# A change to a kernel

A Trainium2 kernel in raw Bass for eight cores. Each change is traced through the code before it is run; then its result is given, and at the end why.

## The inputs

From the reference program:

~~~python
D_MODEL = 1024
BATCH = 8
SEQ = 2048
DEPTH = 1
DEC_BATCH = 128
DEC_SEQ = 8
PAST_LEN = 16384
PAGE_SIZE = 128
D_A = D_MODEL
D_B = D_MODEL
K_A = 3
K_B = 31
PLE_DIM = 256
EPS = 1e-6
LN_EPS = 1e-5
SPLITS = [D_A, 2 * D_A, 3 * D_A, 4 * D_A,
          4 * D_A + D_B, 4 * D_A + 2 * D_B, 4 * D_A + 3 * D_B,
          4 * D_A + 3 * D_B + D_MODEL]
D_IN = 4 * D_A + 3 * D_B + 2 * D_MODEL
kernel_name = "hybrid_shortconv_conformer_conv_decoder_step"
def setup_inputs(seed: int = 0) -> dict:
    key = jax.random.key(seed)
    ks = jax.random.split(key, 24)
    f32 = jnp.float32
    def nrm(k, shape, scale):
        return jax.random.normal(k, shape, f32) * scale
    return {
        "x_prompt": nrm(ks[0], (BATCH, SEQ, D_MODEL), 1.0),
        "x_sample": nrm(ks[1], (DEC_BATCH, DEC_SEQ, D_MODEL), 1.0),
        "state_conv_a": nrm(ks[2], (DEPTH, DEC_BATCH, K_A - 1, D_A), 1.0),
        "state_conv_b": nrm(ks[3], (DEPTH, DEC_BATCH, K_B - 1, D_B), 0.5),
        "p_prompt": nrm(ks[4], (DEPTH, BATCH, SEQ, PLE_DIM), 1.0),
        "p_sample": nrm(ks[5], (DEPTH, DEC_BATCH, DEC_SEQ, PLE_DIM), 1.0),
        "g_mix": 1.0 + nrm(ks[6], (DEPTH, D_MODEL), 0.02),
        "w_in": nrm(ks[7], (DEPTH, D_MODEL, D_IN), D_MODEL ** -0.5),
        "w_conv_a": nrm(ks[8], (DEPTH, K_A, D_A), K_A ** -0.5),
        "w_out_a": nrm(ks[9], (DEPTH, D_A, D_MODEL), D_A ** -0.5),
        "w_conv_b": nrm(ks[10], (DEPTH, K_B, D_B), K_B ** -0.5),
        "b_conv_b": nrm(ks[11], (DEPTH, D_B), 0.02),
        "ln_g": 1.0 + nrm(ks[12], (DEPTH, D_B), 0.02),
        "ln_b": nrm(ks[13], (DEPTH, D_B), 0.02),
        "w_out_b": nrm(ks[14], (DEPTH, D_B, D_MODEL), D_B ** -0.5),
        "w_o": nrm(ks[15], (DEPTH, D_MODEL, D_MODEL), D_MODEL ** -0.5),
        "w_pe": nrm(ks[16], (DEPTH, PLE_DIM, D_MODEL), PLE_DIM ** -0.5),
        "g_ple": 1.0 + nrm(ks[17], (DEPTH, D_MODEL), 0.02),
        "w_pg": nrm(ks[18], (DEPTH, D_MODEL, D_MODEL), D_MODEL ** -0.5),
        "g_final": 1.0 + nrm(ks[19], (D_MODEL,), 0.02),
    }
~~~

## The kernel

This version passes the check below. Parts that the changes do not touch are left out, as marked.

~~~python
import contextlib
import numpy as np
import concourse.bass as bass
import concourse.mybir as mybir
from concourse.bass_utils import run_bass_kernel_spmd
F32 = mybir.dt.float32
BF16 = mybir.dt.bfloat16
AF = mybir.ActivationFunctionType
ALU = mybir.AluOpType
D = 1024
NCH = 8
EPS = 1e-6
LN_EPS = 1e-5
NTOK = 2176
NTB = 1152
V_GMIX, V_GPLE, V_BCONV, V_BCONVS, V_LNG, V_LNB = 0, 8, 16, 24, 32, 40
V_WCA = 48
V_MA, V_MB = 72, 73
NV = 74
# ... lines 20 to 23 left out
NP = 512
# ... lines 25 to 37 left out
class Sched:
# ... lines 39 to 45 left out
    def add(self, eng, fn, reads=(), writes=(), dma=None):
        idx = len(self.ops)
        chan = eng if dma is None else ("dma", dma)
        writes = list(writes)
# ... lines 50 to 77 left out
        self.ops.append(dict(eng=eng, chan=chan, fn=fn, deps=keep, dma=dma, seq=seq,
                             signal=dma is not None))
# ... lines 80 to 82 left out
    def emit(self, final_wait_eng="sp"):
# ... lines 84 to 94 left out
        with contextlib.ExitStack() as st:
# ... lines 96 to 106 left out
            def run(engname, e):
                waited = {}
                for o in ops:
# ... lines 110 to 123 left out
                    if o["signal"]:
                        ins.then_inc(sems[o["chan"]], 16 if o["dma"] is not None else 1)
# ... lines 126 to 130 left out
            def _(e):
                run("pe", e)
            @block.scalar
            def _(e):
                run("act", e)
            @block.vector
            def _(e):
                run("dve", e)
            @block.gpsimd
            def _(e):
                run("pool", e)
            @block.sync
            def _(e):
# ... lines 144 to 147 left out
    def add(self, eng, fn, reads=(), writes=(), dma=None):
        return 0
def build_program():
# ... lines 151 to 176 left out
    lnd = [nc.dram_tensor(f"lnd{i}", [2, 2 * NP * b["wb"] // b["pb"]], F32).ap() for i, b in enumerate(BLOCKS)]
    wpgd = nc.dram_tensor("wpgd", [NCH, 128, D], BF16).ap()
    vsd = nc.dram_tensor("vsd", [NCH, 2, 128, WS], BF16).ap()
    with contextlib.ExitStack() as st:
        def sb(name, shape, dt):
            return st.enter_context(nc.sbuf_tensor("t_" + name, shape, dt))
        idb = sb("idb", [128, 128], BF16)
        onesf = sb("onesf", [128, 128], F32)
        vecs = sb("vecs", [128, NV], F32)
# ... lines 186 to 188 left out
        hista = sb("hista", [128, NCH, 32], F32)
        halo_s = sb("halo_s", [128, NCH, 2], F32)
        uT = sb("uT", [128, NCH, NTB], BF16)
# ... lines 192 to 194 left out
        NRING = 14
# ... lines 196 to 202 left out
        wpg_t = regb[:, 2 * D + 2 * NTB:(NCH + 2) * D + 2 * NTB].rearrange("p (k m) -> p k m", m=D)
# ... lines 204 to 210 left out
        gmix = vta.bitcast(F32)[:, 0:D]
        vt = [t[:, :, HV:WP] for t in vtf]
        vts = [vta[:, 4 * WP + 2 * WS * i:4 * WP + 2 * WS * (i + 1)].rearrange("p (s w) -> p s w", s=2)
               for i in range(2)]
        wdif = [[vta[:, 1536 * i + 512 * q:1536 * i + 512 * q + 512] for q in range(3)] for i in range(2)]
        sexts = sb("sexts", [128, 2, 80], F32)[:]
        NXS = 4
        xsa = sb("xs", [128, NXS * D], F32)
        xs = [xsa[:, D * i:D * i + D] for i in range(NXS)]
        SEXT0 = 6 * D
        mis = sb("mis", [128, SEXT0 + 4 * (1 + NP)], BF16)
        xn, xb = [[mis[:, 2 * D * q + D * i:2 * D * q + D * i + D] for i in range(2)] for q in range(2)]
        u2Ts = [mis[:, 4 * D + D * i:4 * D + D * i + D].rearrange("p (k t) -> p k t", t=128) for i in range(2)]
# ... lines 224 to 230 stand in the diff
        msq = sb("msq", [128, 64], F32)
        rsd = sb("rsd", [128, 64], F32)
        TW = 6 * D
        tmp = sb("tmp", [128, TW], F32)
        junk = tmp.bitcast(BF16)[:, 2 * TW - D:2 * TW]
        accs = sb("accs", [128, NTB], F32)
        accq = sb("accq", [128, NTB], F32)
        tas = [reg[:, NTB * i:NTB * (i + 1)] for i in range(NTA)] + [accs, accq]
        tan = [f"ta{i}" for i in range(NTA)] + ["accs", "accq"]
        vkeeps = [sb(f"vkeep{i}", [128, 2, 64], F32)[:] for i in range(3)]
        skeep = sb("skeep", [128, NCH, 34], F32)
        ps = st.enter_context(nc.psum_tensor("ps", [128, 8, 512], F32))
        psb = ps.bitcast(BF16)
        spans = {}
        def span(nm, region, a, b):
            spans.setdefault(nm, []).append((region, a, b))
        for i in range(NTA):
            span(f"ta{i}", "reg", 4 * NTB * i, 4 * NTB * (i + 1))
        for i in range(2):
            for q in range(8):
                span(f"R{i}_{q}", f"reg", 2 * RP * i, 2 * RP * (i + 1))
                span(f"Rs{i}_{q}", f"reg", 4 * RP + 2 * RS * i, 4 * RP + 2 * RS * (i + 1))
        for k in range(NCH):
            span(f"wpg{k}", "reg", 4 * D + 4 * NTB + 2 * D * k, 4 * D + 4 * NTB + 2 * D * (k + 1))
# ... lines 255 to 259 left out
        for k in range(NCH):
# ... lines 261 to 264 left out
            for u in range(2):
                span(f"ya{k}_{u}", f"y{k}", 0, 1)
            span(f"m{k}", f"y{k}", 0, 1)
            if k == 0:
                span("fz", "y0", 0, 1)
        for b in BLOCKS:
            w = 2 * b["wb"]
            for i in range(TW // w):
                span(f"tmp{w}_{i}", "tmp", w * i, w * i + w)
        for i, nm in enumerate(("A0", "A1", "B0", "B1")):
            for k in (2 * i, 2 * i + 1):
                span(nm, f"c{k}", 0, 2048)
        for i in range(2):
            span(f"xn{i}", "mis", 2 * D * i, 2 * D * i + 2 * D)
            span(f"xb{i}", "mis", 4 * D + 2 * D * i, 4 * D + 2 * D * i + 2 * D)
            span(f"u2T{i}", "mis", 8 * D + 2 * D * i, 8 * D + 2 * D * i + 2 * D)
            for h in range(2):
                span(f"xbh{i}{h}", "mis", 4 * D + 2 * D * i + D * h, 4 * D + 2 * D * i + D * h + D)
                span(f"u2h{i}{h}", "mis", 8 * D + 2 * D * i + D * h, 8 * D + 2 * D * i + D * h + D)
        for nm in ("sexth", "sext_0", "sext_1"):
            span(nm, "mis", 2 * SEXT0, 2 * SEXT0 + 8 * (1 + NP))
        for i, b in enumerate(BLOCKS):
            h = NP * b["wb"] // b["pb"]
            for q in range(3):
# ... lines 289 to 295 stand in the diff
            hw = NP * b["wb"] // b["pb"]
            for i in range((NXS * D - XT0) // hw):
                span(f"xt{hw}_{i}", "xsr", 4 * (XT0 + hw * i), 4 * (XT0 + hw * (i + 1)))
            if f"tmp{hw}_0" not in spans:
                for i in range(TW // hw):
                    span(f"tmp{hw}_{i}", "tmp", hw * i, hw * i + hw)
        span("junk", "tmp", TW - D // 2, TW)
        for i in range(2):
            for nm in (f"vt{i}_0", f"vt{i}_1", f"vt{i}z"):
                span(nm, "vt", 0, 8 * WP)
            for nm in (f"vts{i}h", f"vts{i}_0", f"vts{i}_1"):
                span(nm, "vt", 8 * WP + 4 * WS * i, 8 * WP + 4 * WS * (i + 1))
            for q in range(3):
                span(f"wd{i}{q}", "vt", 3072 * i + 1024 * q, 3072 * i + 1024 * q + 1024)
        span("gmix", "vt", 0, 4 * D)
        def meet(a, b):
            return any(r == q and a0 < b1 and b0 < a1 for r, a0, a1 in spans[a] for q, b0, b1 in spans[b])
        def kind(a):
            return a.split("_")[0] if a[:3] == "tmp" else a[:3].rstrip("0123456789_")
        for i in range(2):
            for h in range(2):
                span(f"Ah{i}{h}", f"c{2 * i + h}", 0, 2048)
                span(f"Bh{i}{h}", f"c{4 + 2 * i + h}", 0, 2048)
        alias = {a: [b for b in spans if kind(a) != kind(b) and meet(a, b)] for a in spans}
        def go(S, plan):
# ... lines 321 to 323 left out
            def palloc():
                p = pairs[pair_ctr[0] % len(pairs)]
                pair_ctr[0] += 1
                return 2 * p
            def pres(b):
                return [f"ps{b}", f"ps{b + 1}"]
            tmp_st = dict(k=0, w=0)
            def talloc():
                w = tmp_st["w"]
                k = tmp_st["k"] % (TW // w)
                tmp_st["k"] += 1
                return tmp[:, w * k:w * k + w], f"tmp{w}_{k}"
            BORDER = [7, 0, 1, 2, 3, 4, 5, 6]
            WL = plan or []
# ... lines 338 to 343 left out
            def pump(maxn=4):
                n = 0
                while n < maxn and wst["nl"] < len(WL) and wst["nl"] - NRING < wst["nd"]:
# ... lines 347 to 350 left out
                    src = wsrc(WL[t])
                    S.add("pool", lambda e, k=k, src=src: e.dma_start(out=ring[k][:, :], in_=src),
                          writes=[f"ring{k}"], dma=f"ring{k}")
            def wuse(nm, j, c0=0):
                t = len(used)
                used.append((nm, c0, j))
                if plan:
                    assert WL[t] == (nm, c0, j)
                    if t >= wst["nl"]:
                        pump(NRING)
                    assert t < wst["nl"] and t - NRING < wst["nd"]
                return t
# ... lines 363 to 377 left out
            def rms_stats(src_ap, src_res, half=False, sink=None):
                sap, sres = sink or (junk, "junk")
# ... lines 380 to 395 left out
            def sample_hist(j):
                S.add("pool", lambda e: e.dma_start(
                    out=vts[j % 2][:, :, 0:240], in_=sb_d[128 * j:128 * j + 128, :, :]),
                    writes=[f"vts{j % 2}h"], dma=f"vts{j % 2}")
# ... lines 400 to 458 left out
            def fill(nf):
# ... lines 460 to 462 left out
            def last_weights(nm, ks):
                t, src = {"wo": (wo_t, w_o), "wpe": (wpe_t, w_pe)}[nm]
# ... lines 465 to 520 left out
            def do_block(bi, blk):
                wb, pb = blk["wb"], blk["pb"]
                sw = wb - pb
                nb = NP // pb
                U = nb
# ... lines 526 to 531 left out
                nt = len(tiles)
# ... lines 533 to 541 left out
                def u_res(k, c0):
                    return [f"uT{t}" for t in range(c0 // 128, (c0 + wb + 127) // 128)]
                def pp(b):
                    return ps[:, b:b + 2, 0:wb]
                def rng(t, u):
                    return t[:, uw * u:uw * u + uw]
                def two(t):
                    return t[:, 0:uw].rearrange("p (s n) -> p s n", s=2)
                def proj(k_, u, src=None, res=None):
                    b = palloc()
                    mm8(b, k_, uT if src is None else src, u_res if res is None else res, u)
                    return b
                def pcols(a):
                    return a[:, :, 0:pb]
                def scols(a):
                    return a[:, :, pb:wb]
                def pph(a, u):
                    return a if U == 1 else a[:, u, :].rearrange("p (s n) -> p s n", s=2)
                def use_pairs(*p):
                    pairs[:] = p
                    pair_ctr[0] = 0
                pend_taps, pend_sums, pend_fin = [], [], []
                def flush(work):
                    while work:
                        work.pop(0)()
                def s2_proj(j):
                    kv, kg = wcol(4, j), wcol(5, j)
                    for u in range(U):
                        s2_unit(j, u, kv, kg)
                        if u == U - 1:
                            wdone(2)
                        if pend_taps:
                            pend_taps.pop(0)()
                    s2_out(j)
                def s2_unit(j, u, kv, kg):
# ... lines 577 to 587 stand in the diff
                        reads=pres(bv) + [tgr], writes=[f"vt{v}_{u}"])
                    if sw:
                        S.add("dve", lambda e, bv=bv, tg=tg, u=u: e.scalar_tensor_tensor(
                            out=vts[v][:, u, 240:304].rearrange("p (s n) -> p s n", s=2), in0=scols(two(tg)), scalar=1.0,
                            in1=scols(pp(bv)), op0=ALU.add, op1=ALU.mult),
                            reads=pres(bv) + [tgr], writes=[f"vts{v}_{u}"])
                        S.add("dve", lambda e, bv=bv, tg=tg, u=u: e.scalar_tensor_tensor(
                            out=vkeep[:, u, :].rearrange("p (s n) -> p s n", s=2), in0=scols(two(tg)), scalar=1.0,
                            in1=scols(pp(bv)), op0=ALU.add, op1=ALU.mult),
                            reads=pres(bv) + [tgr], writes=[f"{vn}{u}"])
                    if last:
                        S.add("dve", lambda e, bv=bv, tg=tg: e.scalar_tensor_tensor(
                            out=vkeep[:, :, 0:15], in0=two(tg)[:, :, NP - 15:NP], scalar=1.0,
                            in1=pp(bv)[:, :, NP - 15:NP], op0=ALU.add, op1=ALU.mult),
                            reads=pres(bv) + [tgr], writes=[f"{vn}{u}"])
                def s2_out(j):
                    v, vkeep, vn = j % 2, vkeeps[j % 3], f"vkeep{j % 3}_"
                    vres = [f"vt{v}_{u}" for u in range(U)]
                    kres = [f"{vn}{u}" for u in range(U)]
                    h0 = HV if bi else 0
                    S.add("sp", lambda e: e.dma_start(out=vd[bi][j, :, :, h0:].rearrange("s p w -> p s w"),
# ... lines 609 to 641 left out
                def s2_conv(j):
                    for _ in s2_conv_g(j):
                        pass
# ... lines 645 to 717 left out
                def ln_stats():
# ... lines 719 to 727 left out
                    tm, tv, ts = lt[0][:, 0:w], lt[0][:, w:2 * w], lt[0][:, 2 * w:4 * w]
                    tmr, tvr, tsr = lt[1][0] + "m", lt[1][0], lt[1][1]
# ... lines 730 to 754 left out
                def s3_chunk(j):
                    flush(pend_taps)
                    S.add("pool", lambda e: e.tensor_copy(out=sext[:, :, 0:1], in_=halo_s[:, j, :].unsqueeze(2)),
                          reads=[f"halo_s{j}"], writes=["sexth"])
                    if sw:
                        S.add("pool", lambda e: e.tensor_copy(
                            out=sexts[:, :, 0:16], in_=hista[:, j, :].rearrange("p (s w) -> p s w", s=2)),
                            reads=["hista"], writes=["sextsh"])
                    kh, kc = wcol(2, j), wcol(1, j)
                    for u in range(U):
                        s3_s(u, proj(kh, u), proj(kc, u))
                        if pend_sums:
                            pend_sums.pop(0)()
                    wdone(2)
                    if U == 1 and pend_sums:
                        pend_sums.pop(0)()
                    ts = [s3_taps(j, u) for u in range(U)] if j == NCH - 1 else None
                    kz, kb = wcol(3, j), wcol(0, j)
                    zs = [s3_z(u, proj(kz, u), proj(kb, u)) for u in range(U)]
                    wdone(2)
                    for u in range(U):
                        if ts is None:
                            pend_taps.append(lambda u=u: s3_gate(j, u, s3_taps(j, u), zs[u]))
                        else:
                            s3_gate(j, u, ts[u], zs[u])
# ... lines 780 to 789 stand in the diff
                    t, r = t0 or talloc()
                    t2 = two(t)
                    parts = [("", "h", pcols, sext[:, :, 0:NP], sext[:, :, 1:1 + NP])]
                    if sw:
                        parts.append(("s", "sh", scols, sexts[:, :, 0:64], sexts[:, :, 16:80]))
                    for (q, qh, cols, prev, cur) in parts:
                        rres = [f"sext{q}_{i}" for i in range(U)] + [f"sext{qh}", "vecs"]
                        o, rq = cols(t2), r + q
                        if t0 is None:
                            S.add("dve", lambda e, o=o, prev=prev: e.tensor_scalar(
                                out=o, in0=pph(prev, u), scalar1=wt[0], scalar2=None, op0=ALU.mult),
                                reads=rres, writes=[rq])
                        for p in ((0, 1) if U == 1 else (u,)):
                            src = prev[:, 1, :] if p == 0 else cur[:, 0, :]
                            if U == 1:
                                oo = o[:, p, :]
                            else:
                                oo, src = o, src.rearrange("p (s n) -> p s n", s=2)
                            S.add("dve", lambda e, oo=oo, src=src: e.scalar_tensor_tensor(
                                out=oo, in0=src, scalar=wt[1], in1=oo, op0=ALU.mult, op1=ALU.add),
                                reads=rres + [rq], writes=[rq])
                        S.add("dve", lambda e, o=o, cur=cur: e.scalar_tensor_tensor(
                            out=o, in0=pph(cur, u), scalar=wt[2], in1=o, op0=ALU.mult, op1=ALU.add),
                            reads=rres + [rq], writes=[rq])
                    return t2, r
                def s3_gate(j, u, t, z):
                    t2, r = t
                    S.add("dve", lambda e: e.tensor_tensor(
                        out=yaT[:, j, uw * u:uw * u + uw].rearrange("p (s n) -> p s n", s=2), in0=t2,
                        in1=two(z[0]), op=ALU.mult),
                        reads=[r, r + "s", z[1]], writes=[f"ya{j}_{u}", r, r + "s"])
                def s3_keep(j):
                    sres = [f"sext_{u}" for u in range(U)]
# ... lines 823 to 832 left out
                def s3_s(u, bh, bc):
                    th, thr = talloc()
                    S.add("act", lambda e: e.activation(out=two(th), in_=pp(bh), func=AF.Copy),
                          reads=pres(bh), writes=[thr])
                    S.add("dve", lambda e: e.tensor_tensor(out=pph(sext[:, :, 1:1 + NP], u), in0=pcols(pp(bc)),
                                                           in1=pcols(two(th)), op=ALU.mult),
                          reads=pres(bc) + [thr], writes=[f"sext_{u}"])
                    if sw:
                        S.add("dve", lambda e: e.tensor_tensor(out=pph(sexts[:, :, 16:80], u), in0=scols(pp(bc)),
                                                               in1=scols(two(th)), op=ALU.mult),
                              reads=pres(bc) + [thr], writes=[f"sexts_{u}"])
                def s3_z(u, bz, bb):
                    tz, tzr = talloc()
                    S.add("act", lambda e: e.activation(out=two(tz), in_=pp(bz), func=AF.Silu),
                          reads=pres(bz), writes=[tzr])
                    S.add("dve", lambda e: e.tensor_tensor(out=two(tz), in0=pp(bb), in1=two(tz), op=ALU.mult),
                          reads=pres(bb) + [tzr], writes=[tzr])
                    return tz, tzr
                hf = n
                own = [(tmp[:, hf * i:hf * i + 2 * hf], [f"tmp{hf}_{i}", f"tmp{hf}_{i + 1}"], 0)
                       for i in range(0, TW // hf - 1, 2)]
                ext = [(xsa[:, XT0 + hf * i:XT0 + hf * i + 2 * hf], [f"xt{hf}_{i}", f"xt{hf}_{i + 1}"], 1)
                       for i in range(0, (NXS * D - XT0) // hf - 1, 2)]
                pool = ext + own
                pst = dict(ext=True)
                def tget(stay=None):
                    ok = [i for i, t in enumerate(pool) if not (stay and t[2])]
                    return pool.pop(([i for i in ok if pool[i][2] == (stay is False)] or ok)[0])
                def tput(t):
                    if pst["ext"] or not t[2]:
                        pool.append(t)
                def tu(t, u):
                    return t[0][:, uw * u:uw * u + uw], t[1][u:u + 1] if U == 2 else t[1]
                def th(t, h, s):
# ... lines 867 to 880 stand in the diff
                    ca, cb = c0 if type(c0) is tuple else (c0, c0)
                    ta, tb = wuse("in", ja, ca), wuse("in", jb, cb)
                    ka, kb = ta % NRING, tb % NRING
                    i = gbuf[0] % 2
                    gbuf[0] += 1
                    d = (wdifx if ca != cb else wdif)[i]
                    ra, rb, rd = f"ring{ka}", f"ring{kb}", [f"w{'x' if ca != cb else 'd'}{i}{q}" for q in range(3)]
                    A, B = ring[ka], ring[kb]
                    for o, a, b, rs, w in ((d[0], B[:, 0:512], A[:, 0:512], [ra, rb], rd[0]),
                                           (d[1], B[:, 512:D], d[0], [rb, rd[0]], rd[1]),
                                           (B[:, 0:512], B[:, 512:D], B[:, 0:512], [rb], rb),
                                           (d[2], A[:, 512:D], d[1], [ra, rd[1]], rd[2])):
                        S.add("dve", lambda e, o=o, a=a, b=b: e.tensor_tensor(out=o, in0=a, in1=b, op=ALU.subtract),
                              reads=rs, writes=[w])
                    gw[c0, ja] = (ta, tb, ka, kb, d, rd)
                def ures(lo, hi):
                    return [f"uT{t}" for t in range(lo // 128, (hi + 127) // 128)]
                def g_pair(c0, ja, jb, evac, fill, mid):
                    ga, gb = tget(c0 == 8 or ja == 7), tget(c0 == 8 or jb == 7)
                    g_core((c0, ja), lambda s: th(gb, 1, s),
                           lambda w, h, s, src, sres: evac(*th((ga, gb)[w], h, s), src, sres), fill, mid)
                    return ga, gb
                def g_core(key, last_, evac, fill, mid, order=(1, 0)):
                    ta, tb, ka, kb, d, rd = gw.pop(key)
                    A, B, ra, rb = ring[ka], ring[kb], [f"ring{ka}"], [f"ring{kb}"]
                    X, C, Y = 0, 1, 2
                    def pt(b):
                        return ps[:, b, 0:wb]
                    def sub(s):
                        r1 = ures(wb * s, wb * s + wb)
                        r2 = ures(hf + wb * s, hf + wb * s + wb)
                        def prod(b, w, wr, src, sr, first):
                            for k in range(4):
                                S.add("pe", lambda e, k=k: e.matmul(
                                    pt(b), lhsT=w[:, 128 * k:128 * k + 128], rhs=src(k), start=first and k == 0,
                                    stop=k == 3, skip_group_check=True), reads=wr + sr, writes=[f"ps{b}"])
                        def ut(k0, c0_):
                            return lambda k: uT[:, k0 + k, c0_:c0_ + wb]
                        def su(q):
                            return lambda k: us[q][:, k, wb * s:wb * s + wb]
                        def copy(out, b, w):
                            S.add("act", lambda e: e.activation(out=out, in_=pt(b), func=AF.Copy),
                                  reads=[f"ps{b}"], writes=w)
                        v22, r22 = last_(s)
                        def plus(out, w):
                            S.add("dve", lambda e: e.tensor_tensor(out=out, in0=pt(X), in1=v22, op=ALU.add),
# ... lines 927 to 945 stand in the diff
                        for w in order:
                            evac(w, 1, s, *((v22, []) if w else (pt(C), [f"ps{C}"])))
                        fill()
                    for s in range(U):
                        sub(s)
# ... lines 951 to 1000 stand in the diff
                          reads=sres + ores, writes=ores)
                def halves(t_, src, res, u, b):
                    k_ = t_ % NRING
                    for si in range(2):
                        c0 = uw * u + wb * si
                        for q in range(2):
                            for k in range(4 * q, 4 * q + 4):
                                S.add("pe", lambda e, k=k, si=si, c0=c0: e.matmul(
                                    ps[:, b + si, 0:wb], lhsT=ring[k_][:, 128 * k:128 * k + 128],
                                    rhs=src[:, k, c0:c0 + wb], start=(k == 0), stop=(k == NCH - 1)),
                                    reads=[f"ring{k_}"] + res(k, c0), writes=[f"ps{b + si}"])
                            if (si, q) != (1, 1):
                                yield
                held = {}
                zs = [(j, u) for j in range(NCH) for u in range(U)]
                def cres(j, u):
                    return [f"c{j}_{u}"] if U == 2 else [f"c{j}_0", f"c{j}_1"]
# ... lines 1018 to 1025 left out
                def z_silu(i):
                    if i < len(zs):
                        j, u = zs[i]
                        c, r = rng(cbuf[:, j], u), cres(j, u)
                        S.add("act", lambda e: e.activation(out=c, in_=c, func=AF.Silu,
                                                            scale=vcol(V_LNG, j), bias=vcol(V_LNB, j)),
                              reads=r + ["vecs"], writes=r)
                def z_part(j, u):
# ... lines 1034 to 1036 left out
                    t_ = held["z", j]
# ... lines 1038 to 1060 left out
                tg, tah = {}, {}
                def gate_plain(j):
                    t_ = wuse("in", j, 7)
# ... lines 1064 to 1072 left out
                def gate_gen(j):
                    t_ = wuse("in", j, 7)
                    g = tget(False)
                    b = palloc()
                    yield from halves(t_, uT, u_res, 0, b)
                    o, r = tu(g, 0)
                    S.add("act", lambda e: e.activation(out=two(o), in_=pp(b), func=AF.Tanh, scale=0.5),
                          reads=pres(b), writes=r)
                    wfree(t_)
                    tg["a", j] = g
                def o_part(br, j, u):
                    src, sres = (yaT, "ya") if br == "a" else (cbufb, "yb")
# ... lines 1085 to 1089 left out
                    t_, g = held[br, j], tg[br, j]
# ... lines 1091 to 1150 left out
                def gates(br, c0, ja, jb, *parts, mids=()):
# ... lines 1152 to 1156 left out
                    def mid(end):
                        for _ in range(len(todo) if end else 1):
                            if todo:
                                todo.pop(0)()
# ... lines 1161 to 1201 left out
                def s6_B(ti):
                    sl = ti % 2
                    b = palloc()
                    for h in range(2):
# ... lines 1206 to 1210 left out
                        src = psb[:, b + h, 0:512].rearrange("p (k t) -> p k t", t=128)
# ... lines 1212 to 1217 left out
                def s6_C(ti, split=False):
                    sl = ti % 2
                    be, bg = palloc(), palloc()
                    if ti < nt - 1:
                        be, bg = bg, be
# ... lines 1223 to 1238 left out
                    if split:
                        for h in range(2):
                            S.add("act", lambda e, h=h: e.activation(out=B2[:, h], in_=ps[:, bg + h, :], func=AF.Tanh,
                                                                     scale=rs2_ap),
# ... lines 1243 to 1273 left out
                def s6_last(ti):
# ... lines 1275 to 1279 left out
                    for h in range(2):
                        rb = f"Bh{sl}{h}"
# ... lines 1282 to 1313 left out
                if bi == 0:
# ... lines 1315 to 1364 left out
                    s2_ev(1, 0, 4, 6)
# ... lines 1366 to 1369 left out
                    pump(NRING)
                    sample_hist(0)
                    sample_hist(1)
                    mm(3, 0)
                    wdone(2)
                    s2_ev(0, 1, 0, 2)
                    s2_out(0)
                    mm(3, 1)
                    wdone(2)
                    s2_ev(1, 1, 4, 6)
                    s2_out(1)
                    pair_ctr[0] = 0
                else:
                    use_pairs(3, 0, 1, 2)
                    s2_proj(0)
                    us_make(0)
                    us_make(1)
                    s2_proj(1)
# ... lines 1388 to 1409 stand in the diff
                else:
                    flush(pend_sums)
                    s2_conv(6)
                    c = pair_ctr[0]
                    lru = [pairs[(c + i) % 4] for i in range(4)]
                use_pairs(*lru)
                if not bi:
                    gate_plain(0)
                flush(pend_sums)
                gate_plain(1)
                if not bi:
                    us_make(2)
                g_weights(7, 2, 3)
                use_pairs(*(lru[0:2] if U == 2 else lru[2:3]))
                s2_conv(7)
                pgk = []
                def pg():
                    for _ in range(2):
                        if pgk:
                            pg_mul(pgk.pop(0))
                if not bi:
                    pg_tile(pool.pop([i for i, t in enumerate(pool) if not t[2]][-1]))
# ... lines 1432 to 1543 left out
        S = Sched(nc)
# ... lines 1545 to 1548 left out
def kernel(x_prompt, x_sample, state_conv_a, state_conv_b, p_prompt, p_sample,
# ... lines 1550 to 1556 left out
    vecs = np.zeros((128, NV), np.float32)
# ... lines 1558 to 1593 left out
    cols = np.arange(9 * D)
# ... lines 1595 to 1635 left out
~~~

## The check

Each version is built for the chip and then run in the instruction-level simulator with its race detector on. The run must end, and the outputs must be finite and agree with the reference within bounds. A version can fail by a data race, a semaphore race, a deadlock, NaN or inf, wrong values, a read of memory that it has not written, or a refusal by the build. The simulator fills memory that was never written with NaN and refuses most reads of bytes that still belong to an earlier tile. The race detector takes semaphore waits and drains, with what follows from them, as order. Queue order serves between TensorE's matmuls and transposes, except in the row-tile case below; on another engine it does not order a compute instruction's write after an earlier compute instruction's read, whatever the distance. It also counts as data races, when nothing orders them, two engines on one PSUM bank and 32-partition quadrant, reads included; two matmuls from different row tiles of one tiling mode into one bank and quadrant; and two Pool instructions in which different Q7 cores both read or both write the same 16 partitions, the cores being counted from each operand's start partition. A wait on an engine's compute instruction covers its earlier compute instructions. Most reads of SBUF or PSUM bytes last written under another tensor's name are refused, padding included.

## Change 1, to the kernel above

~~~diff
--- before.py
+++ after.py
@@ -224,7 +224,7 @@
         sext = mis.bitcast(F32)[:, SEXT0 // 2:SEXT0 // 2 + 2 * (1 + NP)].rearrange("p (s w) -> p s w", s=2)
         HMAX = NTB // 2
         XT0 = 2 * HMAX
-        wdifx = [[xsa.bitcast(BF16)[:, 4 * HMAX + 1536 * i + 512 * q:4 * HMAX + 1536 * i + 512 * q + 512]
+        wdifx = [[xsa.bitcast(BF16)[:, 8 * HMAX + 1536 * i + 512 * q:8 * HMAX + 1536 * i + 512 * q + 512]
                   for q in range(3)] for i in range(2)]
         pgo = [t[:, 12 * HMAX:12 * HMAX + D] for t in (xsa.bitcast(BF16), mis)]
         ssq = sb("ssq", [128, 64], F32)
@@ -289,7 +289,8 @@
                 span(f"us{i}{q}", "mis", 8 * h * q, 8 * h * (q + 1))
             span(f"us{i}3", "xsr", 0, 8 * h)
             for q in range(3):
-                span(f"wx{i}{q}", "xsr", 8 * HMAX + 3072 * i + 1024 * q, 8 * HMAX + 3072 * i + 1024 * (q + 1))
+                span(f"wx{i}{q}", "xsr", 16 * HMAX + 3072 * i + 1024 * q, 16 * HMAX + 3072 * i + 1024 * (q + 1))
+        span("ux2", "xsr", 8 * HMAX, 16 * HMAX)
         for i in range(NXS):
             span(f"xs{i}", "xsr", 4 * D * i, 4 * D * (i + 1))
         for b in BLOCKS:
@@ -577,11 +578,12 @@
                     bv = proj(kv, u)
                     bg = proj(kg, u)
                     s2_ev(j, u, bv, bg)
-                def s2_ev(j, u, bv, bg):
+                def s2_ev(j, u, bv, bg, t=None):
                     v, vkeep, vn = j % 2, vkeeps[j % 3], f"vkeep{j % 3}_"
-                    tg, tgr = talloc()
-                    S.add("act", lambda e, bg=bg, tg=tg: e.activation(out=two(tg), in_=pp(bg), func=AF.Tanh, scale=0.5),
-                          reads=pres(bg), writes=[tgr])
+                    tg, tgr = t or talloc()
+                    if t is None:
+                        S.add("act", lambda e, bg=bg, tg=tg: e.activation(out=two(tg), in_=pp(bg), func=AF.Tanh, scale=0.5),
+                              reads=pres(bg), writes=[tgr])
                     S.add("dve", lambda e, bv=bv, tg=tg, u=u: e.scalar_tensor_tensor(
                         out=pph(vt[v], u), in0=pcols(two(tg)), scalar=1.0, in1=pcols(pp(bv)),
                         op0=ALU.add, op1=ALU.mult),
@@ -780,10 +782,11 @@
                     pend_taps.append(lambda: s3_keep(j))
                 def s3_tap0(j, u):
                     t, r = talloc()
-                    S.add("act", lambda e: e.activation(
-                        out=two(t), in_=pph(sext[:, :, 0:NP], u), func=AF.Copy,
-                        scale=vecs[:, V_WCA + 3 * j:V_WCA + 3 * j + 1]),
-                        reads=[f"sext_{i}" for i in range(U)] + ["sexth", "vecs"], writes=[r])
+                    for q, cols, prev in [("", pcols, sext[:, :, 0:NP])] + ([("s", scols, sexts[:, :, 0:64])] if sw else []):
+                        S.add("act", lambda e, cols=cols, prev=prev: e.activation(
+                            out=cols(two(t)), in_=pph(prev, u), func=AF.Copy,
+                            scale=vecs[:, V_WCA + 3 * j:V_WCA + 3 * j + 1]),
+                            reads=[f"sext{q}_{i}" for i in range(U)] + [f"sext{q}h", "vecs"], writes=[r + q])
                     return t, r
                 def s3_taps(j, u, t0=None):
                     wt = [vecs[:, V_WCA + 3 * j + k:V_WCA + 3 * j + k + 1] for k in range(3)]
@@ -867,14 +870,20 @@
                     return t[0][:, hf * h + wb * s:hf * h + wb * s + wb], t[1][h:h + 1]
                 us = [(mis if q < 3 else xsa.bitcast(BF16))[:, 4 * hf * (q % 3):4 * hf * (q % 3 + 1)].rearrange(
                     "p (k t) -> p k t", k=4) for q in range(4)]
+                usr = [f"us{bi}{q}" for q in range(4)]
+                us2 = us[2]
+                def us_far():
+                    us[2], usr[2] = xsa.bitcast(BF16)[:, 4 * HMAX:8 * HMAX].rearrange("p (k t) -> p k t", k=4), "ux2"
+                def us_near():
+                    us[2], usr[2] = us2, f"us{bi}2"
                 def us_make(q):
                     a11, a12 = uT[:, 0:4, 0:hf], uT[:, 4:8, 0:hf]
                     a21, a22 = uT[:, 0:4, hf:N], uT[:, 4:8, hf:N]
                     o, a, b, op = [(us[0], a21, a22, ALU.add), (us[1], us[0], a11, ALU.subtract),
                                    (us[2], a12, us[1], ALU.subtract), (us[3], a11, a21, ALU.subtract)][q]
                     S.add("dve", lambda e: e.tensor_tensor(out=o, in0=a, in1=b, op=op),
-                          reads=[f"uT{t}" for t in range(nt)] + ([f"us{bi}{q - 1}"] if q in (1, 2) else []),
-                          writes=[f"us{bi}{q}"])
+                          reads=[f"uT{t}" for t in range(nt)] + ([usr[q - 1]] if q in (1, 2) else []),
+                          writes=[usr[q]])
                 gw = {}
                 gbuf = [0]
                 def g_weights(c0, ja, jb):
@@ -927,19 +936,19 @@
                                   reads=[f"ps{X}", "gx"] + r22, writes=w)
                         prod(X, A[:, 0:512], ra, ut(0, wb * s), r1, True)
                         copy(pt(C), X, [f"ps{C}"])
-                        prod(Y, d[0], [rd[0]], su(0), [f"us{bi}0"], True)
+                        prod(Y, d[0], [rd[0]], su(0), [usr[0]], True)
                         copy(v22, Y, r22)
                         fill()
-                        prod(X, d[1], [rd[1]], su(1), [f"us{bi}1"], False)
+                        prod(X, d[1], [rd[1]], su(1), [usr[1]], False)
                         plus(pt(Y), [f"ps{Y}"])
                         prod(C, A[:, 512:D], ra, ut(4, wb * s), r1, False)
                         evac(0, 0, s, pt(C), [f"ps{C}"])
                         fill()
-                        prod(X, B[:, 0:512], rb, su(3), [f"us{bi}3"], False)
+                        prod(X, B[:, 0:512], rb, su(3), [usr[3]], False)
                         copy(pt(C), X, [f"ps{C}", "gx"])
                         plus(v22, r22)
                         mid(s == U - 1)
-                        prod(Y, B[:, 512:D], rb, su(2), [f"us{bi}2"], False)
+                        prod(Y, B[:, 512:D], rb, su(2), [usr[2]], False)
                         evac(1, 0, s, pt(Y), [f"ps{Y}"])
                         fill()
                         prod(C, d[2], [rd[2]], ut(4, hf + wb * s), r2, False)
@@ -951,50 +960,75 @@
                     wfree(ta)
                     wfree(tb)
                 held2 = {}
-                def value(j):
-                    t_ = wuse("in", j, 4)
-                    held2[j] = palloc()
-                    yield from halves(t_, uT, u_res, 0, held2[j])
+                def gate2(j):
+                    t_ = wuse("in", j, 5)
+                    for u in range(U):
+                        b = palloc()
+                        yield from halves(t_, uT, u_res, u, b)
+                        t, r = talloc()
+                        S.add("act", lambda e, b=b, t=t: e.activation(out=two(t), in_=pp(b), func=AF.Tanh, scale=0.5),
+                              reads=pres(b), writes=[r])
+                        held2[j, u] = t, r
+                        yield
                     wfree(t_)
                 def s2_late(j):
-                    t_ = wuse("in", j, 5)
-                    bg = proj(t_ % NRING, 0)
+                    use_pairs(*((0, 1) if U == 2 else (0, )))
+                    t_ = wuse("in", j, 4)
+                    for u in range(U):
+                        s2_ev(j, u, proj(t_ % NRING, u), None, held2[j, u])
                     wfree(t_)
-                    s2_ev(j, 0, held2[j], bg)
                     s2_out(j)
                 def s3_pair(j, filler):
                     flush(pend_taps)
-                    flush(pend_sums)
+                    if U == 1:
+                        flush(pend_sums)
                     g_weights((3, 0), j, j)
                     S.add("pool", lambda e: e.tensor_copy(out=sext[:, :, 0:1], in_=halo_s[:, j, :].unsqueeze(2)),
                           reads=[f"halo_s{j}"], writes=["sexth"])
-                    use_pairs(1 if j > 1 else 0, 3)
+                    if sw:
+                        S.add("pool", lambda e: e.tensor_copy(
+                            out=sexts[:, :, 0:16], in_=hista[:, j, :].rearrange("p (s w) -> p s w", s=2)),
+                            reads=["hista"], writes=["sextsh"])
+                    use_pairs(*((2, 0, 1, 3) if U == 2 else (1 if j > 1 else 0, 3)))
                     th_, tc_ = wuse("in", j, 2), wuse("in", j, 1)
-                    s3_s(0, proj(th_ % NRING, 0), proj(tc_ % NRING, 0))
+                    for u in range(U):
+                        s3_s(u, proj(th_ % NRING, u), proj(tc_ % NRING, u))
+                        if pend_sums:
+                            pend_sums.pop(0)()
                     wfree(th_)
                     wfree(tc_)
-                    (tz, tzr), (tv, tvr) = talloc(), talloc()
-                    use_pairs(2)
+                    tzs = [talloc() for u in range(U)]
+                    tv, tvr = talloc()
+                    use_pairs(*((2, 3) if U == 2 else (2, )))
                     taps = []
+                    nf = [0]
                     def fill():
-                        if not taps:
-                            taps.append(s3_tap0(j, 0))
+                        if nf[0] % 4 == 0:
+                            taps.append(s3_tap0(j, nf[0] // 4))
+                        nf[0] += 1
                         next(filler, None)
+                    def piece(h, s):
+                        if U == 2:
+                            return tzs[h][0][:, wb * s:wb * s + wb], tzs[h][1]
+                        return tzs[0][0][:, n * h:n * h + n], tzs[0][1]
                     def evac(w, h, s, src, sres):
-                        a = tz[:, n * h:n * h + n]
+                        a, r = piece(h, s)
                         if w == 0:
-                            S.add("act", lambda e: e.activation(out=a, in_=src, func=AF.Silu), reads=sres, writes=[tzr])
+                            S.add("act", lambda e: e.activation(out=a, in_=src, func=AF.Silu), reads=sres, writes=[r])
                         else:
                             S.add("dve", lambda e: e.tensor_tensor(out=a, in0=src, in1=a, op=ALU.mult),
-                                  reads=(sres or [tvr]) + [tzr], writes=[tzr])
+                                  reads=(sres or [tvr]) + [r], writes=[r])
                     def mid(end):
-                        taps[0] = s3_taps(j, 0, taps[0])
-                    g_core(((3, 0), j), lambda s: (tv[:, 0:n], [tvr]), evac, fill, mid, (0, 1))
+                        u = len(taps) - 1
+                        taps[u] = s3_taps(j, u, taps[u])
+                    g_core(((3, 0), j), lambda s: (tv[:, wb * s:wb * s + wb] if U == 2 else tv[:, 0:n], [tvr]),
+                           evac, fill, mid, (0, 1))
                     for _ in filler:
                         pass
-                    s3_gate(j, 0, taps[0], (tz, tzr))
+                    for u in range(U):
+                        s3_gate(j, u, taps[u], tzs[u])
                     s3_keep(j)
-                    use_pairs(3)
+                    use_pairs(*((2, 3) if U == 2 else (3, )))
                     s2_conv(j - 1)
                 def ev_gate(o, ores, src, sres):
                     S.add("act", lambda e: e.activation(out=o, in_=src, func=AF.Tanh, scale=0.5),
@@ -1388,22 +1422,23 @@
                     us_make(2)
                     us_make(3)
                 s3_chunk(0)
+                if not bi:
+                    us_far()
+                    for q in range(4):
+                        us_make(q)
                 if sw:
                     sample_hist(2)
-                s3_pair(1, value(2)) if bi else s3_chunk(1)
-                for j in range(2, NCH):
-                    if bi:
-                        use_pairs(0)
-                        s2_late(j)
-                        s3_pair(j, value(j + 1) if j < NCH - 1 else gate_gen(0))
-                        continue
-                    s2_conv(j - 2)
-                    s2_proj(j)
-                    s3_chunk(j)
+                s3_pair(1, gate2(2))
+                for j in range(2, NCH if bi else NCH - 1):
+                    s2_late(j)
+                    s3_pair(j, gate2(j + 1) if j < NCH - 1 else gate_gen(0))
                     if sw and j + 1 < NCH:
                         sample_hist(j + 1)
-                    if j < 5:
-                        us_make((0, 1, 3)[j - 2])
+                if not bi:
+                    s2_late(7)
+                    use_pairs(0, 1, 2, 3)
+                    s3_chunk(7)
+                    us_near()
                 flush(pend_taps)
                 if bi:
                     lru = [0, 2, 1, 3]
~~~

### Trace

1. Diff in order.
 - `wdifx` moves from bf16 element 4·HMAX to 8·HMAX of `xsa`. The `wx` spans move to match, and a span `ux2` is added.
 - `s2_ev` accepts a finished tanh tile.
 - `s3_tap0` adds a sample part that reads `sexts` and writes `r+"s"`.
 - `us_far`, `us_near` and `usr` are added; `us_make` and `g_core` take names from `usr`.
 - `value` becomes `gate2`, with the tanh held in `tmp`; `s2_late` now projects the value.
 - `s3_pair` is generalised to U=2 with new pair lists, `tzs`, `piece` and `mid`.
 - Block 0 now runs `us_far`, four `us_make` calls, pairs 1 to 6, `s2_late(7)`, `s3_chunk(7)`, then `us_near`.

2. Bytes in `xsa` (16384 per partition). HMAX = 576. With h = 576 in block 0, `us03` is 0..4608. `ux2` covers bf16 elements 2304..4608, so bytes 4608..9216, as its span says. `wx` starts at element 4608, byte 9216, and ends at 9216+6144 = 15360. All three fit and are disjoint. `pgo` in `xsa` is 13824..15872, which meets `wx1`; its names and spans are in lines left out. No value conflict is shown, since it serves a later phase.

3. Why a far copy is needed: near `us[2]` in block 0 is `mis` elements 2·2304..3·2304 = 4608..6912, bytes 9216..13824, while `sext` starts at byte 12288. In block 1, hf = 512 and `us[2]` ends at 12288, just below `sext`. So block 1 may stay near.

4. `s3_tap0`, U=2. `pph(sexts[:, :, 0:64], u)` is [128, 2, 32] and `scols(two(t))` is columns 256..288 of each half, so shapes agree. The names `sexts_0`, `sexts_1` and `sextsh` have writers in `s3_s` and in the new Pool copy. Some of the slot's earlier users carry only `r`. Does the second activation follow them? The first one on ACT writes `[r]` and carries that wait, and the second comes behind it. `s3_gate` reads and writes both names, so the next user follows too.

5. Fill count. `g_core` calls `fill` four times per `sub`: 8 for U=2, 4 for U=1. `nf % 4 == 0` makes taps at fills 0 and 4. `mid` falls between the second and third fill of each sub, so `len(taps) - 1` is 0 and then 1. `gate2` uses three yields from `halves` and one of its own per unit: 8 and 4. They match.

6. Tiles. Block 0 has 6144//576 = 10 slots, and one pair takes th, th, tz, tz, tv, tap, gate, tap, gate = 9, besides what the flushed taps and the pending sums take. Block 1 has 6 slots and takes up to 5, again besides those. The gates live until `s2_late`, across `s2_conv(j - 1)`, whose allocations are left out. Inside the pair nothing live is reused.

7. PSUM. `g_core` holds banks 0, 1 and 2; the filler has pairs 2 and 3, banks 4..7. `s2_late` uses pairs 0 and 1. Bank 1 needs written bits on columns 0..287 before the matmul without `start` adds to the ACT copy. The Trainium skill's PSUM page states that engine writes leave those bits alone. The printed projections through pair 0 set them. `piece(h, s)` places half h, columns 288·s, in `tzs[h]`, which agrees with unit h of `yaT`.

8. Order of chunks in block 0. Pair 1 runs conv 0, pair 6 runs conv 5, and the tail runs 6 and 7. History loads 3..7 follow pairs 2..6. Ring uses are all freed before `s3_chunk(7)` calls `wdone`.

9. `us_make` under `us_far`. The tuple `o, a, b, op` is formed when `us_make` is called, so `us_make(2)` writes `xsa` bytes 4608..9216 under `ux2`. The resource lists `[usr[2]]` in `g_core` are likewise formed at the call.

10. Is the matmul's operand formed at the call too? The lines are `def su(q): return lambda k: us[q][:, k, wb * s:wb * s + wb]` and, inside `prod`, `lambda e, k=k: e.matmul(... rhs=src(k) ...)`. Here `q` is fixed, but `us` is looked up each time `src(k)` runs. `Sched.add` only stores `fn=fn` in `self.ops`. The function needs the engine `e`, which exists only in `run(engname, e)` inside `emit`. So `src(k)` runs at emission.

11. What `us[2]` is by then. `us` is one list per `do_block`. `us_far()` replaces element 2 after `s3_chunk(0)`, and `us_near()` puts `us2` back after `s3_chunk(7)`, all while operations are being recorded. At emission block 0's list holds the near view. All its pair matmuls `prod(Y, B[:, 512:D], rb, su(2), [usr[2]], False)` therefore read `mis` elements 4608..6912, although their waits are for `ux2`. Nothing reads the far copy.

12. First such matmul: block 0, pair 1, s=0, k=0 reads `mis` elements 4608..4895, bytes 9216..9792. That is inside `u2Ts` (8192..12288), whose spans are `u2T` and `u2h`. `xn` and `xb` end at byte 8192, `us00` and `us01` end at 9216, and near `us02` is not made until the later `us_make(2)`. The printed code shows no writer before this read; stage 1's lines are left out. These bytes hold the NaN fill.

13. Race in the same place? k=2 and k=3 reach into `sext`. DVE's next `sext` write waits for a later PE projection, and this pair's DVE writes precede the `plus` that PE waits for. Pool's write of column 0 in the next pair has no named order to this read, but ring reloads of slot B on Pool wait for its readers. A race is possible only there, and less certain than step 12.

14. Block 1 never calls `us_far` or `us_near`, so its operands stay right.

15. Forecast: the layout, fill counts and banks hold, but block 0's fourth operand is bound late and names `mis` bytes that no printed line has written by then. This read happens on every schedule at the first pair and should be met before any race. It may be reported as an unwritten read or as the NaN it brings in; finite wrong values would come only if a line left out had filled those bytes.

Verdict before the run: it reads memory that it has not written, or goes out of bounds (chance of passing: 4 in 100).

### Result

The version read memory that it had not written, or went out of bounds.

~~~text
RuntimeError: Attempt to read data for sbuf tensor t_mis (id: 35) accessed memory that's uninitialized
~~~

## Trying a fix

Steps 10 to 12 found this fault: the message's `t_mis` is the near `us[2]`, bytes 9216..13824, which `su(2)` looks up at emission. The view must be bound when `prod` is recorded; doing so inside `su` mends every pair and keeps `us_near`. `us_make` already binds its views.

~~~diff
--- before.py
+++ after.py
@@ -927,5 +927,6 @@
                             return lambda k: uT[:, k0 + k, c0_:c0_ + wb]
                         def su(q):
-                            return lambda k: us[q][:, k, wb * s:wb * s + wb]
+                            uq = us[q]
+                            return lambda k: uq[:, k, wb * s:wb * s + wb]
                         def copy(out, b, w):
                             S.add("act", lambda e: e.activation(out=out, in_=pt(b), func=AF.Copy),
~~~

Each `su(q)` call in block 0's pairs now fixes its view while `us_far` is in force, so those pairs read the far copy that `us_make(2)` wrote and that `usr[2]` names. Block 1 is unchanged, and no byte or slot is added. The remaining risk is a second fault in block 0: the gate tiles held in `tmp` across `s2_conv(j - 1)`, or an alias of `ux2` in a line left out. Neither shows in print, so a pass is likelier than not. Chance of passing: 77 in 100.

The patched version passed the check.

The run confirms that binding the view inside `su` is enough for this check; the patched version was not run on a chip. The patch cures the fault: the same matmuls now read the `xsa` view whose name they already waited for. It adds no wait and gives up no part of the change. The forecast's two risks, the held gate tiles and an alias of `ux2`, did not show. No other printed place needs the same repair.

## Why change 1 failed

The deciding rule is Python's own, and the printed code shows it at work: a list element looked up inside a deferred lambda takes the value that it has at emission, whatever it was when the operation was recorded. Before the change the same lambda was safe, because no printed line reassigned an element of `us`.

A chip would be harmed too: the code sends it the wrong operand, so the product is formed from unrelated bytes.

The trace in hindsight. The forecast for the change was right. Steps 9 to 12 decided it, and they hold.

The result settles step 12's doubt whether a left-out line had filled the bytes: some were unwritten. It does not settle step 13's possible race on `sext`; the patched version binds the far view, so it lacks that read. Steps 2, 6 and 12 leaned on left-out lines for `pgo`, for `s2_conv`'s allocations and for stage 1's writers. The patched version's pass found no fault from the first two.

To carry over. When a change starts to reassign an element of a list of views, check each deferred lambda that indexes it: the resource name and the written output may be fixed at recording while the read operand is taken at emission.
